# A change to a kernel

A Trainium2 kernel in raw Bass. Each change is traced through the code before it is run; then its result is given, and at the end why.

## The inputs

From the reference program:

~~~python
D_MODEL = 1024
BATCH = 1
SEQ = 1024
DEPTH = 1
CHUNK = 64
MEM_LEN = 256
CONV_WIDTH = D_MODEL // 2
CONV_K = 3
SB_HEADS = 8
SB_HEAD_DIM = 64
SB_WIDTH = SB_HEADS * SB_HEAD_DIM
MIX_WIDTH = CONV_WIDTH + SB_WIDTH
Q_BLOCK = 128
XA_HEADS = 4
XA_HEAD_DIM = D_MODEL // XA_HEADS
XA_WIDTH = XA_HEADS * XA_HEAD_DIM
N_EXPERTS = 32
TOP_K = 4
D_EXPERT = D_MODEL
SWIGLU_ALPHA = 1.702
SWIGLU_LIMIT = 7.0
MOE_BLOCK = 128
EPS = 1e-6
kernel_name = "hybrid_shortconv_stickbreaking_memxattn_moe"
_drawn_inputs = setup_inputs
def setup_inputs(seed: int = 0) -> dict:
    key = jax.random.key(seed)
    ks = jax.random.split(key, 24)
    f32 = jnp.float32
    L = DEPTH
    def nrm(k, shape, scale):
        return jax.random.normal(k, shape, f32) * scale
    def gain(k, shape):
        return 1.0 + 0.05 * jax.random.normal(k, shape, f32)
    return {
        "x": nrm(ks[0], (BATCH, SEQ, D_MODEL), 1.0),
        "mem": nrm(ks[1], (BATCH, MEM_LEN, D_MODEL), 1.0),
        "g_mix": gain(ks[2], (L, D_MODEL)),
        "w_in": nrm(ks[3], (L, D_MODEL, 3 * MIX_WIDTH), D_MODEL ** -0.5),
        "w_conv": nrm(ks[4], (L, CONV_K, CONV_WIDTH), CONV_K ** -0.5),
        "g_conv_out": gain(ks[5], (L, CONV_WIDTH)),
        "g_sb_out": gain(ks[6], (L, SB_WIDTH)),
        "w_out": nrm(ks[7], (L, MIX_WIDTH, D_MODEL), MIX_WIDTH ** -0.5),
        "g_xattn": gain(ks[8], (L, D_MODEL)),
        "g_mem": gain(ks[9], (L, D_MODEL)),
        "w_xq": nrm(ks[10], (L, D_MODEL, XA_WIDTH), D_MODEL ** -0.5),
        "w_xkv": nrm(ks[11], (L, D_MODEL, 2 * XA_WIDTH), D_MODEL ** -0.5),
        "w_xo": nrm(ks[12], (L, XA_WIDTH, D_MODEL), XA_WIDTH ** -0.5),
        "g_ffn": gain(ks[13], (L, D_MODEL)),
        "w_router": nrm(ks[14], (L, D_MODEL, N_EXPERTS), D_MODEL ** -0.5),
        "b_router": nrm(ks[15], (L, N_EXPERTS), 0.01),
        "w_gate_up": nrm(ks[16], (L, N_EXPERTS, D_MODEL, 2 * D_EXPERT), D_MODEL ** -0.5),
        "b_gate_up": nrm(ks[17], (L, N_EXPERTS, 2 * D_EXPERT), 0.01),
        "w_down": nrm(ks[18], (L, N_EXPERTS, D_EXPERT, D_MODEL), D_EXPERT ** -0.5),
        "b_down": nrm(ks[19], (L, N_EXPERTS, D_MODEL), 0.01),
        "g_final": gain(ks[20], (D_MODEL,)),
    }
def setup_inputs(seed=0):
    import zlib
    import numpy as np
    out = dict(_drawn_inputs(seed))
    spreads = {}
    factors = {'g_xattn': 4.876,
     'g_mem': 3.705,
     'b_router': 11.936,
     'b_gate_up': 33.683,
     'b_down': 39.054}
    for name, (base, spread) in spreads.items():
        noise = np.random.default_rng([zlib.crc32(name.encode()), seed]).standard_normal(out[name].shape)
        drawn = base * np.exp(spread * noise) if base else spread * noise
        out[name] = __import__('jax').numpy.asarray(drawn.astype(out[name].dtype))
    for name, factor in factors.items():
        out[name] = (out[name] * factor).astype(out[name].dtype)
    return out
~~~

## The kernel

This version passes the check below. Parts that the changes do not touch are left out, as marked.

~~~python
from contextlib import ExitStack
import concourse.bass as bass
from concourse import mybir
f32 = mybir.dt.float32
f32r = mybir.dt.float32r
bf16 = mybir.dt.bfloat16
i32 = mybir.dt.int32
u32 = mybir.dt.uint32
ALU = mybir.AluOpType
ACT = mybir.ActivationFunctionType
AX = mybir.AxisListType.X
P = 128
# ... lines 13 to 20 left out
NE, TOPK = 32, 4
# ... lines 22 to 27 left out
RAW = 4
UNIT = 2048
# ... lines 30 to 45 left out
class Ring:
    def __init__(self, nc, ctx, units):
        self.nc, self.units = nc, units
        self.raw = ctx.enter_context(nc.sbuf_tensor("w_raw", [P, RAW, UNIT], f32))
        self.ready = [ctx.enter_context(nc.semaphore(f"w_loaded{s}")) for s in range(RAW)]
        self.hi_done = ctx.enter_context(nc.semaphore("w_hi_done"))
        self.lo_done = ctx.enter_context(nc.semaphore("w_lo_done"))
    def load(self, sp, n):
        if n >= len(self.units):
            return
        if n >= RAW:
            sp.wait_ge(self.lo_done, n - RAW + 1)
        ap = self.units[n]
        dst = self.raw[:, n % RAW, :].rearrange("p (k c) -> p k c", k=ap.shape[1])
        sp.dma_start(dst, ap).then_inc(self.ready[n % RAW], 16)
    def hi(self, act, n, dst):
        act.wait_ge(self.ready[n % RAW], 16 * (n // RAW + 1))
        self.nc.scalar.copy(dst, self.raw[:, n % RAW, :]).then_inc(self.hi_done, 1)
    def lo(self, dve, n, hi, dst):
        dve.wait_ge(self.hi_done, n + 1)
        self.nc.vector.tensor_tensor(dst, self.raw[:, n % RAW, :], hi.bitcast(f32),
                                     ALU.subtract).then_inc(self.lo_done, 1)
# ... lines 68 to 71 left out
class RowNorm:
    def __init__(self, nc, ctx, name, src, ready, gain, gain_ready, ident, eps, banks, dest, hn_free=None, scratch=None):
# ... lines 74 to 81 left out
        self.sumsq_done, self.rms_done, self.inv_done, self.rows_done, self.turned, self.hi_done, \
            self.lo_done = [ctx.sem(f"{name}_{s}") for s in
# ... lines 84 to 108 left out
    def pe_turn(self, pe, t):
        pe.wait_ge(self.rows_done, t + 1)
        nb = len(self.banks)
        for q in range(2):
            n = 2 * t + q
            if n >= nb:
                pe.wait_ge(self.lo_done, n - nb + 1)
# ... lines 116 to 127 left out
    def dve_lo(self, dve, t):
        for q in range(2):
            hi, lo = self.dest(t, q)
            dve.wait_ge(self.hi_done, 2 * t + q + 1)
            self.nc.vector.tensor_tensor(lo, self.bank(t, q), hi.bitcast(f32),
                                         ALU.subtract).then_inc(self.lo_done, 1)
class Kit:
    pass
def constants(nc, ctx, k):
    def sb(name, shape, dt=f32):
        return ctx.enter_context(nc.sbuf_tensor(name, shape, dt))
# ... lines 139 to 142 left out
    made = ctx.enter_context(nc.semaphore("consts_made"))
# ... lines 144 to 155 left out
def stage_projections(nc, k, x, g_mix, w_conv):
    with Stage(nc) as ctx:
        def sb(name, shape, dt=f32):
            return ctx.enter_context(nc.sbuf_tensor(name, shape, dt))
# ... lines 160 to 162 left out
        w_hi, w_lo = sb("p_whi", [P, SL, UNIT], f32r), sb("p_wlo", [P, SL, UNIT], f32r)
# ... lines 164 to 201 left out
        with nc.Block() as block:
            @block.sync
            def _(sp):
                sp.dma_start(gain, gain_row(g_mix)).then_inc(g_in, 16)
                for t in range(TT):
# ... lines 207 to 210 left out
                    if t == 1:
# ... lines 212 to 215 left out
                        for n in range(RAW):
                            k.ring.load(sp, n)
                for n in range(RAW, 12 + RAW):
                    k.ring.load(sp, n)
                sp.wait_ge(wc_in, 48)
            @block.scalar
            def _(act):
# ... lines 223 to 227 left out
                for n in range(SL):
                    k.ring.hi(act, n, w_hi[:, n, :])
                g = 0
                for n in range(12):
# ... lines 232 to 245 left out
                    if n + SL < 12:
                        act.wait_ge(mm_done, unit_end[n])
                        k.ring.hi(act, n + SL, w_hi[:, n % SL, :])
            @block.vector
            def _(dve):
# ... lines 251 to 255 left out
                for n in range(SL):
                    k.ring.lo(dve, n, w_hi[:, n, :], w_lo[:, n, :])
                dve.wait_ge(wc_in, 48)
                g = steps = 0
                for n in range(12):
# ... lines 261 to 291 left out
                    if n + SL < 12:
                        k.ring.lo(dve, n + SL, w_hi[:, n % SL, :], w_lo[:, n % SL, :])
            @block.tensor
            def _(pe):
                for t in range(TT):
                    norm.pe_turn(pe, t)
                pe.wait_ge(norm.lo_done, 2 * TT)
                for g, (n, kind, f, th) in enumerate(groups):
                    if g == 0 or groups[g - 1][0] != n:
                        pe.wait_ge(k.ring.lo_done, n + 1)
# ... lines 302 to 316 left out
def stage_stick(nc, k):
    with Stage(nc) as ctx:
        def sb(name, shape, dt=f32):
            return ctx.enter_context(nc.sbuf_tensor(name, shape, dt))
# ... lines 321 to 335 left out
        NS, ZB = len(steps), 5
# ... lines 337 to 344 left out
        with nc.Block() as block:
            @block.gpsimd
            def _(pool):
                nc.gpsimd.memset(neg_ones[:, :], -1.0).then_inc(made, 1)
                nc.gpsimd.memset(mask[:, :], 0.0).then_inc(made, 1)
                pool.wait_ge(made, 2)
                nc.gpsimd.affine_select(out=neg_tri[:, :], in_=neg_ones[:, :], compare_op=ALU.is_ge, fill=0.0,
                                        base=0, pattern=[[-1, P]], channel_multiplier=1).then_inc(made, 1)
                nc.gpsimd.affine_select(out=mask[:, :], in_=mask[:, :], compare_op=ALU.is_ge, fill=-1e30,
                                        base=-1, pattern=[[1, P]], channel_multiplier=-1).then_inc(made, 1)
                for n, (pair, T, j, h, c0, first, final) in enumerate(steps):
                    if final:
                        continue
                    pool.wait_ge(sp_done, n + 1)
                    if n >= 4:
                        pool.wait_ge(cum_done, n - 1)
                    new, old = later[:, h, j % 2, :], later[:, h, (j + 1) % 2, :]
                    if first:
                        nc.gpsimd.tensor_copy(new[:, c0:N], S[:, n % 3, c0:N]).then_inc(later_done, 1)
                        continue
                    p0 = max(0, (j + 1) * P - T * N)
                    pool.wait_ge(later_done, later_count[n - 2])
                    nc.gpsimd.tensor_tensor(new[:, p0:N], old[:, p0:N], S[:, n % 3, p0:N], ALU.add
                                            ).then_inc(later_done, 1)
                    if p0 > c0:
                        nc.gpsimd.tensor_copy(new[:, c0:p0], S[:, n % 3, c0:p0]).then_inc(later_done, 1)
            @block.tensor
            def _(pe):
                pe.wait_ge(made, 4)
                for i in range(NS + 4):
                    if i < NS:
                        pair, T, j, h, c0, first, final = steps[i]
                        if i >= ZB:
                            pe.wait_ge(a_done, i - ZB + 1)
                        r = slice(64 * h, 64 * h + 64)
                        diag = j >= 4 * T
                        last = nc.tensor.matmul(z(i)[:, c0:N], k.k[r, pair, j * P:(j + 1) * P],
                                                k.q[r, pair, T * N + c0:(T + 1) * N], start=True, stop=True)
                        if diag:
                            last = nc.tensor.matmul(z(i)[:, c0:c0 + P], k.ident_bf[:, :], mask[:, :],
                                                    start=False, stop=True, skip_group_check=True)
                        last.then_inc(z_done, 1)
                    n = i - 3
                    if 0 <= n < NS:
                        pair, T, j, h, c0, first, final = steps[n]
                        pe.wait_ge(sp_done, n + 1)
                        last = nc.tensor.matmul(z(n)[:, c0:N], neg_tri[:, :], S[:, n % 3, c0:N], start=False,
                                                stop=True, skip_group_check=True)
                        if not first:
                            p0 = max(0, (j + 1) * P - T * N)
                            pe.wait_ge(later_done, later_count[n - 2])
                            last = nc.tensor.matmul(z(n)[:, p0:N], neg_ones[:, :], later[:, h, (j + 1) % 2, p0:N],
                                                    start=False, stop=True, skip_group_check=True)
                        last.then_inc(cum_done, 1)
                    n = i - 4
                    if 0 <= n < NS:
                        pair, T, j, h, c0, first, final = steps[n]
                        unit = pair * 2 + T
                        if first and unit >= 2:
                            pe.wait_ge(o_done, unit - 1)
                        pe.wait_ge(a_done, n + 1)
                        nc.tensor.matmul(ps[64 * h:64 * h + 64, o_bank(n), c0:N],
                                         k.v[:, j, (2 * pair + h) * HD:(2 * pair + h + 1) * HD],
                                         A[:, n % 3, c0:N], start=first, stop=final,
# ... lines 409 to 414 stand in the diff
                        act.wait_ge(z_done, i + 1)
                        if i >= 3:
                            act.wait_ge(l_done, i - 2)
                        nc.scalar.activation(E[:, i % 3, c0:N], z(i)[:, c0:N], ACT.Exp).then_inc(e_done, 1)
                    n = i - 1
                    if 0 <= n < NS:
                        c0 = steps[n][4]
                        act.wait_ge(cap_done, n + 1)
                        if n >= 3:
                            act.wait_ge(sp_done, n - 2)
                        nc.scalar.activation(L[:, n % 3, c0:N], E[:, n % 3, c0:N], ACT.Ln, bias=1.0
                                             ).then_inc(l_done, 1)
                    n = i - 4
                    if 0 <= n < NS:
                        c0 = steps[n][4]
                        act.wait_ge(cum_done, n + 1)
                        if n >= 3:
                            act.wait_ge(av_done, n - 2)
                        nc.scalar.activation(A[:, n % 3, c0:N], z(n)[:, c0:N], ACT.Exp).then_inc(a_done, 1)
            @block.vector
            def _(dve):
                for i in range(NS + 6):
                    if i < NS:
                        c0 = steps[i][4]
                        dve.wait_ge(e_done, i + 1)
                        nc.vector.tensor_scalar(E[:, i % 3, c0:N], E[:, i % 3, c0:N], 2.0 ** 60, None, ALU.min
                                                ).then_inc(cap_done, 1)
                    n = i - 1
                    if 0 <= n < NS:
                        c0 = steps[n][4]
                        dve.wait_ge(l_done, n + 1)
                        if n >= 3:
                            dve.wait_ge(cum_done, n - 2)
                            dve.wait_ge(later_done, max(1, later_count[n - 3]))
                        nc.vector.tensor_tensor(S[:, n % 3, c0:N], z(n)[:, c0:N], L[:, n % 3, c0:N], ALU.max
                                                ).then_inc(sp_done, 1)
                    n = i - 6
                    if 0 <= n < NS and steps[n][6] and steps[n][3] == 1:
                        pair, T = steps[n][0:2]
                        dve.wait_ge(av_done, n + 1)
                        nc.vector.tensor_copy(k.o[:, pair, T * N:(T + 1) * N], ps[:, o_bank(n), :]
                                              ).then_inc(o_done, 1)
def stage_mixer_norms(nc, k, g_conv, g_sb):
    with Stage(nc) as ctx:
        def sb(name, shape, dt=f32):
            return ctx.enter_context(nc.sbuf_tensor(name, shape, dt))
        def sem(name):
            return ctx.sem(name)
        ps = k.ps
        ones, blk = sb("mn_ones", [P, P]), sb("mn_blocks", [P, P])
        sq = sb("mn_sq", [P, 2, N])
        root, inv = sb("mn_root", [P, 2, N]), sb("mn_inv", [P, 2, N])
        out = sb("mn_out", [P, 2, N])
        gt = sb("mn_gain", [P, 8])
        made, g_in, sq_done, ss_done, root_done, inv_done, out_done, hi_done, lo_done = (
            sem("mn_" + s) for s in ("made", "g_in", "sq", "ss", "root", "inv", "out", "hi", "lo"))
        jobs = []
        for th in range(2):
            jobs.append(([(k.y, f) for f in range(4)], th, ones, CW, 0))
        for pair in range(4):
            for th in range(2):
# ... lines 476 to 482 left out
        with nc.Block() as block:
# ... lines 484 to 535 left out
            def _(dve):
                dve.wait_ge(g_in, 32)
                for ji, (tiles, th, _, _, base) in enumerate(jobs):
# ... lines 539 to 543 left out
                    for m, (src, f) in enumerate(tiles):
                        n = out_at[ji] + m
                        if n >= 2:
                            dve.wait_ge(lo_done, n - 1)
# ... lines 548 to 552 left out
                        nc.vector.tensor_tensor(k.act_lo[:, base + m, cols], out[:, n % 2, :],
                                                k.act_hi[:, base + m, cols].bitcast(f32), ALU.subtract
                                                ).then_inc(lo_done, 1)
def stage_memory(nc, k, mem, g_mem, first_unit):
    with Stage(nc) as ctx:
        def sb(name, shape, dt=f32):
            return ctx.enter_context(nc.sbuf_tensor(name, shape, dt))
# ... lines 560 to 563 left out
        w_hi, w_lo = sb("m_whi", [P, SL, UNIT], f32r), sb("m_wlo", [P, SL, UNIT], f32r)
# ... lines 565 to 572 left out
        with nc.Block() as block:
            @block.sync
            def _(sp):
# ... lines 576 to 578 left out
                for n in range(first_unit + RAW, first_unit + 8 + RAW):
                    k.ring.load(sp, n)
            @block.scalar
            def _(act):
# ... lines 583 to 587 left out
                for n in range(SL):
                    k.ring.hi(act, first_unit + n, w_hi[:, n, :])
                for n in range(8):
# ... lines 591 to 598 left out
                    if n + SL < 8:
                        k.ring.hi(act, first_unit + n + SL, w_hi[:, n % SL, :])
            @block.vector
            def _(dve):
# ... lines 603 to 607 left out
                for n in range(8):
                    if n >= SL:
                        dve.wait_ge(mm_done, 2 * (n - SL) + 2)
                    k.ring.lo(dve, first_unit + n, w_hi[:, n % SL, :], w_lo[:, n % SL, :])
            @block.tensor
            def _(pe):
                for t in range(2):
                    norm.pe_turn(pe, t)
                pe.wait_ge(norm.lo_done, 4)
                for n in range(8):
                    pe.wait_ge(k.ring.lo_done, first_unit + n + 1)
# ... lines 619 to 633 left out
def stage_residual(nc, k, name, x_from, x_to, gain_ap, first_unit, router=None):
    with Stage(nc) as ctx:
        def sb(nm, shape, dt=f32):
            return ctx.enter_context(nc.sbuf_tensor(f"{name}_{nm}", shape, dt))
# ... lines 638 to 640 left out
        w_hi, w_lo = sb("whi", [P, 4, UNIT], f32r), sb("wlo", [P, 4, UNIT], f32r)
# ... lines 642 to 659 left out
        with nc.Block() as block:
            @block.sync
            def _(sp):
# ... lines 663 to 668 left out
                for n in range(first_unit + RAW, first_unit + 4 + RAW):
                    k.ring.load(sp, n)
# ... lines 671 to 687 left out
            def _(act):
                for n in range(4):
                    k.ring.hi(act, first_unit + n, w_hi[:, n, :])
                for t in range(TT + 1):
# ... lines 692 to 695 left out
                    elif t:
                        for q in range(2):
# ... lines 698 to 700 left out
                            nc.scalar.copy(ht[:, (t - 1) % 2, 4 * q:4 * q + 4, :], norm.bank(t - 1, q)
                                           ).then_inc(norm.lo_done, 1)
            @block.vector
            def _(dve):
                for n in range(4):
                    k.ring.lo(dve, first_unit + n, w_hi[:, n, :], w_lo[:, n, :])
# ... lines 707 to 725 left out
            def _(pe):
                pe.wait_ge(k.ring.lo_done, first_unit + 4)
                for t in range(TT + 2):
# ... lines 729 to 742 left out
                    if router is not None and t >= 2:
                        if t == 2:
                            pe.wait_ge(r_in, 32)
                        pe.wait_ge(norm.lo_done, 2 * (t - 1))
# ... lines 747 to 750 left out
def stage_cross(nc, k, first_unit):
    with Stage(nc) as ctx:
        def sb(nm, shape, dt=f32):
            return ctx.enter_context(nc.sbuf_tensor(f"x_{nm}", shape, dt))
# ... lines 755 to 758 left out
        w_hi, w_lo = sb("whi", [P, SL, UNIT], f32r), sb("wlo", [P, SL, UNIT], f32r)
# ... lines 760 to 763 left out
        mm_done, evac, sc_done, max_done, nm_done, exp_done, inv_done, p_done, turned, pt_done, o_done, \
            hi_done, lo_done = (sem(s) for s in ("mm", "evac", "sc", "max", "nm", "exp", "inv", "p", "turned",
# ... lines 766 to 769 left out
        with nc.Block() as block:
            @block.sync
            def _(sp):
                for n in range(first_unit + RAW, first_unit + 4 + RAW):
                    k.ring.load(sp, n)
            @block.scalar
            def _(act):
                for n in range(SL):
                    k.ring.hi(act, first_unit + n, w_hi[:, n, :])
                for n in range(4):
# ... lines 780 to 784 left out
                    if n + SL < 4:
                        k.ring.hi(act, first_unit + n + SL, w_hi[:, n % SL, :])
# ... lines 787 to 814 left out
            def _(dve):
                for n in range(4):
                    if n >= SL:
                        dve.wait_ge(mm_done, 4 * (n - SL + 1))
                    k.ring.lo(dve, first_unit + n, w_hi[:, n % SL, :], w_lo[:, n % SL, :])
                for i in range(NSX + 2):
# ... lines 821 to 832 left out
                    if 0 <= n < NSX and n % 4 == 3:
                        u = n // 4
                        h, th = u // 2, u % 2
                        for d in range(2):
# ... lines 837 to 839 left out
                            nc.vector.tensor_tensor(k.act_lo[:, 2 * h + d, c], ps[:, g % 4, :],
                                                    k.act_hi[:, 2 * h + d, c].bitcast(f32), ALU.subtract
                                                    ).then_inc(lo_done, 1)
            @block.tensor
            def _(pe):
                for n in range(4):
                    pe.wait_ge(k.ring.lo_done, first_unit + n + 1)
# ... lines 847 to 858 left out
                for i in range(NSX + 2):
# ... lines 860 to 877 left out
                    if 0 <= n < NSX and n % 4 == 3:
# ... lines 879 to 881 left out
                        for d in range(2):
                            g = 2 * u + d
                            if g >= 4:
                                pe.wait_ge(lo_done, g - 3)
# ... lines 886 to 890 left out
def stage_routing(nc, k):
    with Stage(nc) as ctx:
        def sb(nm, shape, dt=f32):
            return ctx.enter_context(nc.sbuf_tensor(f"r_{nm}", shape, dt))
# ... lines 895 to 1035 left out
                step(V.tensor_scalar(fields[:, 3:4], t32[:, 0:1], float(NBLK - 1), None, ALU.add))
                step(V.tensor_copy(fields[:, 4:5], end_i[:, NE - 1:NE]))
                step(V.tensor_scalar(fields[:, 5:6], end_b[:, NE - 1:NE], -1.0, float(USED), ALU.mult, ALU.add))
                step(V.tensor_copy(fi[:, :], fields[:, :]), "fields")
                dve.wait_ge(mm_done, 3)
                step(V.memset(k.rows[:, USED:NBLK + 1], 0))
                step(V.tensor_copy(k.rows[:, 0:USED], ps[:, 2, 0:USED]))
                dve.wait_ge(mm_done, 4)
                step(V.tensor_copy(k.sel[:, :], ps[0:3 * NE, 3, 0:P]))
            @block.tensor
            def _(pe):
                pe.wait_ge(made, 7)
                pe.wait_ge(v, marks["member"])
                m = member[:, :, :].rearrange("p t e -> p (t e)")
                nc.tensor.matmul(ps[:, 0, 0:TT * NE], upper[:, :], m, start=True, stop=True).then_inc(mm_done, 1)
                nc.tensor.matmul(ps[:, 1, 0:TT * NE], ones[:, :], m, start=True, stop=True).then_inc(mm_done, 1)
                pe.wait_ge(v, marks["in_blk"])
                for q in range(Q):
                    last = nc.tensor.matmul(ps[:, 2, 0:64], in_off[:, q, :], in_blk[:, q, :], start=(q == 0),
                                            stop=(q == Q - 1))
                last.then_inc(mm_done, 1)
                pe.wait_ge(v, marks["ie3"])
                nc.tensor.transpose(ps[0:3 * NE, 3, 0:P], ie3[:, :, :].rearrange("p a e -> p (a e)"), k.ident[:, :]
                                    ).then_inc(mm_done, 1)
            @block.scalar
            def _(act):
                act.wait_ge(v, marks["rel"])
                nc.scalar.activation(ex[:, :, :], rel[:, :, :], ACT.Exp).then_inc(ex_done, 1)
            @block.sync
            def _(sp):
                sp.wait_ge(v, marks["fields"])
                sp.dma_start(k.table_dram, fi[:, :]).then_inc(table_io, 16)
                sp.wait_ge(table_io, 16)
                sp.dma_start(k.table[0:1, :], k.table_dram.rearrange("(o i) f -> o (i f)", o=1)).then_inc(table_io, 16)
                sp.wait_ge(table_io, 32)
def split_biases(nc, bias, b_gate_up, b_down):
    with Stage(nc) as ctx:
        def sb(nm, dt):
            return ctx.enter_context(nc.sbuf_tensor(f"b_{nm}", [NE, 3 * D], dt))
        left, part = sb("left", f32), sb("part", bf16)
        b_in, step = (ctx.sem(f"b_{s}") for s in ("in", "step"))
        with nc.Block() as block:
            @block.sync
            def _(sp):
                sp.dma_start(left[:, 0:2 * D], b_gate_up[0]).then_inc(b_in, 16)
                sp.dma_start(left[:, 2 * D:3 * D], b_down[0]).then_inc(b_in, 16)
            @block.vector
            def _(dve):
                dve.wait_ge(b_in, 32)
                for p in range(3):
                    if p:
                        dve.wait_ge(step, 3 * p)
                    nc.vector.tensor_copy(part[:, :], left[:, :]).then_inc(step, 1)
                    dve.wait_ge(step, 3 * p + 1)
                    nc.vector.tensor_copy(bias[NE * p:NE * (p + 1), :], part[:, :]).then_inc(step, 1)
                    nc.vector.tensor_tensor(left[:, :], left[:, :], part[:, :], ALU.subtract).then_inc(step, 1)
E_FIELD, TWO_FIELD, B0_FIELD, B1_FIELD, N_FIELD, REST_FIELD = range(6)
def stage_experts(nc, k, w_gate_up, b_gate_up, w_down, b_down):
    with Stage(nc) as ctx:
        def sb(nm, shape, dt=f32):
            return ctx.enter_context(nc.sbuf_tensor(f"e_{nm}", shape, dt))
# ... lines 1097 to 1106 stand in the diff
        xg = sb("xg", [P, 2, D])
        ridx = sb("ridx", [P, 2], i32)
        y = sb("y", [P, 2, D])
        gt, up, sg = sb("gt", [P, 2, 2, 256]), sb("up", [P, 2, 2, 256]), sb("sg", [P, 2, 2, 256])
        sel = sb("sel", [3 * NE, P], bf16)
        zero = sb("zero", [P, D])
        zeroed, zero_made = sem("zeroed"), sem("zero_made")
        sp_passed, act_passed, pool_passed = sem("sp_passed"), sem("act_passed"), sem("pool_passed")
        w_in = [sem(f"w_in{s}") for s in range(NR)]
        hi_done, lo_done, chunk_done, up_free, y_free = (sem(s) for s in ("w_hi", "w_lo", "chunk", "up_free", "y_free"))
        g_done, u_done, sg_done, t_done, a_done = (sem(s) for s in ("gate", "up", "sigmoid", "prod", "act"))
        at_turned, at_hi, at_lo = sem("at_turned"), sem("at_hi"), sem("at_lo")
        x_in, ridx_done, xt_turned, xt_hi, xt_lo = (sem(s) for s in ("x_in", "ridx", "xt_turned", "xt_hi", "xt_lo"))
# ... lines 1120 to 1127 stand in the diff
            h = u % 2
            w = w_gate_up[0, bass.ds(e, 1)] if u < 8 else w_down[0, bass.ds(e, 1)]
            c = (u // 2) if u < 8 else (u - 8) // 2
            return w.rearrange("o (k p) n -> (o p) k n", p=P)[:, 4 * h:4 * h + 4, c * N:(c + 1) * N]
        def load(sp, e, u):
            sp.dma_start(raw(u).rearrange("p (k c) -> p k c", k=4), weights(e, u)).then_inc(w_in[u % NR], 16)
# ... lines 1134 to 1140 stand in the diff
            nc.vector.tensor_tensor(w_lo[:, u % NS, :], raw(u), w_hi[:, u % NS, :].bitcast(f32), ALU.subtract
                                    ).then_inc(lo_done, 1)
        def x_bank(q):
            return ps[:, 6 + q % 2, :].rearrange("p (k b c) -> p k b c", k=2, b=2)
        def a_bank(c):
            return ps[:, 4 + c % 2, :].rearrange("p (k b c) -> p k b c", k=2, b=2)
        def x_hi_part(act, j, q):
            act.wait_ge(xt_turned, 4 * j + q + 1)
            nc.scalar.copy(x_hi[:, 2 * q:2 * q + 2, :, :], x_bank(q)).then_inc(xt_hi, 1)
        def x_lo_part(dve, j, q):
            dve.wait_ge(xt_hi, 4 * j + q + 1)
            nc.vector.tensor_tensor(x_lo[:, 2 * q:2 * q + 2, :, :], x_bank(q),
                                    x_hi[:, 2 * q:2 * q + 2, :, :].bitcast(f32), ALU.subtract).then_inc(xt_lo, 1)
        def a_hi_part(act, i, c):
            act.wait_ge(at_turned, 4 * i + c + 1)
            nc.scalar.copy(a_hi[:, 2 * c:2 * c + 2, :, :], a_bank(c)).then_inc(at_hi, 1)
        def a_lo_part(dve, i, c):
            dve.wait_ge(at_hi, 4 * i + c + 1)
            nc.vector.tensor_tensor(a_lo[:, 2 * c:2 * c + 2, :, :], a_bank(c),
                                    a_hi[:, 2 * c:2 * c + 2, :, :].bitcast(f32), ALU.subtract).then_inc(at_lo, 1)
        def x_turn(pe, j, q):
            if q == 0:
                pe.wait_ge(x_in, 32 * (j + 1))
            pe.wait_ge(xt_lo, 4 * j + q + 1)
            for kk in range(2):
                for b in range(2):
                    c = (2 * q + kk) * P
                    last = nc.tensor.transpose(x_bank(q)[:, kk, b, :], xg[:, b, c:c + P], k.ident[:, :])
            last.then_inc(xt_turned, 1)
        def fetch_rows(pool, j):
            b0 = field(pool, j, B0_FIELD, NBLK - 2)
            nc.gpsimd.tensor_copy(ridx[:, :], k.rows[:, bass.ds(b0, 2)]).then_inc(ridx_done, 1)
            pool.wait_ge(ridx_done, j + 1)
            pool.sem_inc(pool_passed, 1)
            for b in range(2):
                nc.gpsimd.indirect_dma_start(
                    out=xg[:, b, :], out_offset=None, in_=k.h_rows,
                    in_offset=bass.IndirectOffsetOnAxis(ap=ridx[:, b:b + 1], axis=0)).then_inc(x_in, 16)
        def part_products(pe, c, b, ks, start, stop_bias):
            src_hi, src_lo = (x_hi, x_lo) if c < 4 else (a_hi, a_lo)
            out = ps[:, 2 * (c % 2) + b, :]
            for kk in ks:
                u = 2 * c + kk // 4
                cols = slice((kk % 4) * N, (kk % 4 + 1) * N)
                last = mm3(nc, out, src_hi[:, kk, b, :], src_lo[:, kk, b, :], w_hi[:, u % NS, cols],
                           w_lo[:, u % NS, cols], start and kk == ks[0], False)
            if stop_bias:
                last = nc.tensor.matmul(out, sel[:, :], bias[:, c * N:(c + 1) * N], start=False, stop=True)
            return last
        with nc.Block() as block:
            @block.sync
            def _(sp):
                e0 = field(sp, 0, E_FIELD, NE - 1)
                for u in range(NR):
                    load(sp, e0, u)
                sp.wait_ge(zero_made, 1)
                rest = sp.value_load(k.table[0:1, REST_FIELD:REST_FIELD + 1], min_val=1, max_val=USED - 1)
                with sp.Fori(0, rest) as b:
                    sp.dma_start(k.y_rows[bass.ds((USED - 1) - b, 1)].rearrange("o p n -> (o p) n"), zero[:, :]).then_inc(zeroed, 16)
                items = sp.value_load(k.table[0:1, N_FIELD:N_FIELD + 1], min_val=1, max_val=48)
                with sp.Fori(0, items) as i:
                    e = field(sp, i, E_FIELD, NE - 1)
                    e_next = field(sp, i + 1, E_FIELD, NE - 1)
                    for u in range(NU):
                        sp.wait_ge(lo_done, NU * i + u + 1)
# ... lines 1206 to 1212 stand in the diff
            @block.gpsimd
            def _(pool):
                nc.gpsimd.memset(zero[:, :], 0.0).then_inc(zero_made, 1)
                fetch_rows(pool, 0)
                items = pool.value_load(k.table[0:1, N_FIELD:N_FIELD + 1], min_val=1, max_val=48)
                with pool.Fori(0, items) as i:
                    pool.wait_ge(xt_turned, 4 * i + 4)
                    fetch_rows(pool, i + 1)
                    for c in range(4):
                        pool.wait_ge(sg_done, 4 * i + c + 1)
                        pool.wait_ge(t_done, 4 * i + c + 1)
                        nc.gpsimd.tensor_tensor(gt[:, c % 2, :, :], up[:, c % 2, :, :], sg[:, c % 2, :, :], ALU.mult
                                                ).then_inc(a_done, 1)
                pool.wait_ge(x_in, items * 32 + 32)
# ... lines 1227 to 1256 stand in the diff
                            act.wait_ge(y_stored, 32 * i)
                        nc.scalar.copy(y[:, :, (c - 4) * N:(c - 3) * N], pgu(c)).then_inc(y_free, 1)
                        if c == 5:
                            act.wait_ge(y_free, 2 * i + 4)
                            b0 = field(act, i, B0_FIELD, NBLK - 2)
                            b1 = field(act, i, B1_FIELD, NBLK - 1)
                            act.dma_start(k.y_rows[bass.ds(b0, 1)].rearrange("o p n -> (o p) n"), y[:, 0, :]
# ... lines 1264 to 1271 stand in the diff
            def _(dve):
                V = nc.vector
# ... lines 1274 to 1283 stand in the diff
                        n = 4 * i + c + 1
                        dve.wait_ge(chunk_done, 6 * i + c + 1)
                        bank = pgu(c)
                        V.tensor_scalar(gt[:, c % 2, :, :], bank[:, :, 0:N:2], LIMIT, None, ALU.min).then_inc(g_done, 1)
                        V.tensor_scalar(up[:, c % 2, :, :], bank[:, :, 1:N:2], LIMIT, -LIMIT, ALU.min, ALU.max
                                        ).then_inc(up_free, 1)
                        dve.wait_ge(up_free, n)
# ... lines 1291 to 1315 stand in the diff
                    x_turn(pe, 0, q)
                items = pe.value_load(k.table[0:1, N_FIELD:N_FIELD + 1], min_val=1, max_val=48)
                with pe.Fori(0, items) as i:
                    two = field(pe, i, TWO_FIELD, 1)
                    def products(c, ks, start, stop):
                        with pe.If(two > 0):
                            part_products(pe, c, 1, ks, start, stop)
                        return part_products(pe, c, 0, ks, start, stop)
                    def act_turn(c):
                        pe.wait_ge(a_done, 4 * i + c + 1)
                        if c >= 2:
                            pe.wait_ge(at_lo, 4 * i + c - 1)
                        for kk in range(2):
                            for b in range(2):
                                last = nc.tensor.transpose(a_bank(c)[:, kk, b, :], gt[:, c % 2, b, kk * P:(kk + 1) * P],
                                                           k.ident[:, :])
                        last.then_inc(at_turned, 1)
                    def parts_ready(u):
                        pe.wait_ge(lo_done, NU * i + u + 1)
                    for c in range(4):
                        if c == 0:
                            pe.wait_ge(xt_lo, 4 * i + 6)
                            pe.wait_ge(sel_done, i + 1)
                        if c < 2:
                            pe.wait_ge(y_free, 2 * i + c + 1)
                        else:
                            pe.wait_ge(up_free, 4 * i + c - 1)
                        parts_ready(2 * c + 1)
                        products(c, list(range(KT)), True, True).then_inc(chunk_done, 1)
                        if c >= 1:
                            act_turn(c - 1)
                    x_turn(pe, i + 1, 0)
                    x_turn(pe, i + 1, 1)
                    pe.wait_ge(up_free, 4 * i + 3)
                    pe.wait_ge(at_lo, 4 * i + 3)
                    parts_ready(9)
                    products(4, list(range(6)), True, False)
                    act_turn(3)
                    x_turn(pe, i + 1, 2)
                    x_turn(pe, i + 1, 3)
                    pe.wait_ge(up_free, 4 * i + 4)
                    parts_ready(10)
                    products(5, list(range(4)), True, False)
                    pe.wait_ge(at_lo, 4 * i + 4)
                    products(4, [6, 7], False, True).then_inc(chunk_done, 1)
                    parts_ready(11)
                    products(5, [4, 5, 6, 7], False, True).then_inc(chunk_done, 1)
def stage_combine(nc, k, x_from, g_final, out):
    with Stage(nc) as ctx:
        def sb(nm, shape, dt=f32):
            return ctx.enter_context(nc.sbuf_tensor(f"c_{nm}", shape, dt))
        def sem(nm):
            return ctx.sem(f"c_{nm}")
        GB, XB = 8, 3
        got = sb("got", [P, GB, D])
        xt, gain, junk, stat = sb("xt", [P, XB, D]), sb("gain", [P, D]), sb("junk", [P, D]), sb("stat", [P, 3, TT])
        row_in = [sem(f"row_in{i}") for i in range(GB)]
        x_in = [sem(f"x_in{i}") for i in range(XB)]
        g_in, added, sumsq, root, inv, scaled = (sem(s) for s in ("g_in", "added", "sumsq", "root", "inv", "scaled"))
        stored = [sem(f"stored{i}") for i in range(XB)]
        Q = TT * TOPK
        with nc.Block() as block:
# ... lines 1378 to 1434 left out
def program(nc, x, mem, g_mix, w_in, w_conv, g_conv_out, g_sb_out, w_out, g_xattn, g_mem, w_xq, w_xkv, w_xo,
# ... lines 1436 to 1443 left out
    w_in_units = cols(w_in, 3 * D)
# ... lines 1445 to 1451 left out
    with ExitStack() as ctx:
        def sb(scope, name, shape, dt=f32):
            return scope.enter_context(nc.sbuf_tensor(name, shape, dt))
# ... lines 1455 to 1461 left out
        k.ring = Ring(nc, ctx, units)
# ... lines 1463 to 1488 left out
_INS = ["x", "mem", "g_mix", "w_in", "w_conv", "g_conv_out", "g_sb_out", "w_out", "g_xattn", "g_mem", "w_xq", "w_xkv",
# ... lines 1490 to 1510 left out
~~~

## The check

Each version is built for the chip and then run in the instruction-level simulator with its race detector on. The run must end, and the outputs must be finite and agree with the reference within bounds. A version can fail by a data race, a semaphore race, a deadlock, NaN or inf, wrong values, a read of memory that it has not written, or a refusal by the build. The simulator fills memory that was never written with NaN and refuses most reads of bytes that still belong to an earlier tile.

## Change 1, to the kernel above

~~~diff
--- before.py
+++ after.py
@@ -409,6 +409,7 @@
                                          skip_group_check=True).then_inc(av_done, 1)
             @block.scalar
             def _(act):
+                nc.scalar.preload_act_table_set("natural_log_exp_and_others")
                 for i in range(NS + 4):
                     if i < NS:
                         c0 = steps[i][4]
@@ -1097,10 +1098,9 @@
         def sem(nm):
             return ctx.sem(f"e_{nm}")
         ps = k.ps
-        NR, NS, NU = 6, 4, 12
+        NR, NS, NU = RAW, 6, 12
         bias = sb("bias", [3 * NE, 3 * D], bf16)
         split_biases(nc, bias, b_gate_up, b_down)
-        raw2 = sb("raw2", [P, 2, UNIT])
         w_hi, w_lo = sb("whi", [P, NS, UNIT], f32r), sb("wlo", [P, NS, UNIT], f32r)
         x_hi, x_lo = sb("xhi", [P, KT, 2, P], f32r), sb("xlo", [P, KT, 2, P], f32r)
         a_hi, a_lo = sb("ahi", [P, KT, 2, P], f32r), sb("alo", [P, KT, 2, P], f32r)
@@ -1120,8 +1120,7 @@
         y_done, sel_done = sem("y"), sem("sel")
         y_stored = sem("y_stored")
         def raw(u):
-            s = u % NR
-            return k.ring.raw[:, s, :] if s < RAW else raw2[:, s - RAW, :]
+            return k.ring.raw[:, u % NR, :]
         def field(eng, i, f, top):
             return eng.value_load(k.table[0:1, bass.ds(i * 8 + f, 1)], min_val=0, max_val=top)
         def weights(e, u):
@@ -1134,7 +1133,7 @@
         def pgu(c):
             return ps[:, 2 * (c % 2):2 * (c % 2) + 2, :]
         def split_hi(act, i, u):
-            act.wait_ge(w_in[u % NR], 16 * (2 * i + u // NR + 1))
+            act.wait_ge(w_in[u % NR], 16 * (NU // NR * i + u // NR + 1))
             nc.scalar.copy(w_hi[:, u % NS, :], raw(u)).then_inc(hi_done, 1)
         def split_lo(dve, i, u):
             dve.wait_ge(hi_done, NU * i + u + 1)
@@ -1206,7 +1205,7 @@
                         v_ = u + NR
                         load(sp, e if v_ < NU else e_next, v_ % NU)
                 for s in range(NR):
-                    sp.wait_ge(w_in[s], items * 32 + 16)
+                    sp.wait_ge(w_in[s], items * (16 * (NU // NR)) + 16)
                     sp.sem_inc(sp_passed, 1)
                 sp.wait_ge(zeroed, rest * 16)
                 sp.sem_inc(sp_passed, 1)
@@ -1227,30 +1226,30 @@
                 pool.sem_inc(pool_passed, 1)
             @block.scalar
             def _(act):
-                for q in range(4):
-                    x_hi_part(act, 0, q)
+                nc.scalar.preload_act_table_set("sigmoid_and_others")
                 for u in range(NS):
                     split_hi(act, 0, u)
+                    if u == 1:
+                        for q in range(4):
+                            x_hi_part(act, 0, q)
                 items = act.value_load(k.table[0:1, N_FIELD:N_FIELD + 1], min_val=1, max_val=48)
                 with act.Fori(0, items) as i:
                     for c in range(4):
                         act.wait_ge(g_done, 4 * i + c + 1)
                         nc.scalar.activation(sg[:, c % 2, :, :], gt[:, c % 2, :, :], ACT.Sigmoid, scale=ALPHA
                                              ).then_inc(sg_done, 1)
-                        if c < 3:
-                            for u in (2 * c + 4, 2 * c + 5):
-                                act.wait_ge(chunk_done, 6 * i + c + 1)
-                                split_hi(act, i, u)
                         if c >= 1:
                             a_hi_part(act, i, c - 1)
+                        if c < 3:
+                            split_hi(act, i, 2 * c + 6)
+                            split_hi(act, i, 2 * c + 7)
                     x_hi_part(act, i + 1, 0)
                     x_hi_part(act, i + 1, 1)
-                    act.wait_ge(chunk_done, 6 * i + 4)
-                    split_hi(act, i, 10)
+                    split_hi(act, i, 12)
                     a_hi_part(act, i, 3)
                     x_hi_part(act, i + 1, 2)
                     x_hi_part(act, i + 1, 3)
-                    split_hi(act, i, 11)
+                    split_hi(act, i, 13)
                     for c in (4, 5):
                         act.wait_ge(chunk_done, 6 * i + c + 1)
                         if c == 4:
@@ -1264,8 +1263,8 @@
                                           ).then_inc(y_stored, 16)
                             act.dma_start(k.y_rows[bass.ds(b1, 1)].rearrange("o p n -> (o p) n"), y[:, 1, :]
                                           ).then_inc(y_stored, 16)
-                        split_hi(act, i, 2 * c + 4)
-                        split_hi(act, i, 2 * c + 5)
+                        split_hi(act, i, 2 * c + 6)
+                        split_hi(act, i, 2 * c + 7)
                 act.wait_ge(y_stored, items * 32)
                 act.sem_inc(act_passed, 1)
             @block.vector
@@ -1274,10 +1273,11 @@
                 V.memset(ps[:, 0:4, :], 0.0).then_inc(y_free, 2)
                 V.memset(ps[:, 6:8, :], 0.0).then_inc(xt_lo, 2)
                 V.tensor_copy(sel[:, :], k.sel[:, 0:1].broadcast_to((3 * NE, P))).then_inc(sel_done, 1)
-                for q in range(4):
-                    x_lo_part(dve, 0, q)
                 for u in range(NS):
                     split_lo(dve, 0, u)
+                    if u == 1:
+                        for q in range(4):
+                            x_lo_part(dve, 0, q)
                 items = dve.value_load(k.table[0:1, N_FIELD:N_FIELD + 1], min_val=1, max_val=48)
                 with dve.Fori(0, items) as i:
                     for c in range(4):
@@ -1291,25 +1291,25 @@
                         dve.wait_ge(g_done, n)
                         V.scalar_tensor_tensor(out=up[:, c % 2, :, :], in0=up[:, c % 2, :, :], scalar=1.0,
                                                in1=gt[:, c % 2, :, :], op0=ALU.add, op1=ALU.mult).then_inc(t_done, 1)
-                        if c < 3:
-                            split_lo(dve, i, 2 * c + 4)
-                            split_lo(dve, i, 2 * c + 5)
                         if c >= 1:
                             a_lo_part(dve, i, c - 1)
+                        if c < 3:
+                            split_lo(dve, i, 2 * c + 6)
+                            split_lo(dve, i, 2 * c + 7)
                     x_lo_part(dve, i + 1, 0)
                     x_lo_part(dve, i + 1, 1)
-                    split_lo(dve, i, 10)
+                    split_lo(dve, i, 12)
                     a_lo_part(dve, i, 3)
                     x_lo_part(dve, i + 1, 2)
                     x_lo_part(dve, i + 1, 3)
-                    split_lo(dve, i, 11)
+                    split_lo(dve, i, 13)
                     for c in (4, 5):
                         dve.wait_ge(chunk_done, 6 * i + c + 1)
                         if c == 5:
                             V.tensor_copy(sel[:, :], k.sel[:, bass.ds(i + 1, 1)].broadcast_to((3 * NE, P))
                                           ).then_inc(sel_done, 1)
-                        split_lo(dve, i, 2 * c + 4)
-                        split_lo(dve, i, 2 * c + 5)
+                        split_lo(dve, i, 2 * c + 6)
+                        split_lo(dve, i, 2 * c + 7)
             @block.tensor
             def _(pe):
                 for q in range(4):
~~~

### Trace

1. The hunks, in order.
   - stage_stick scalar: adds `preload_act_table_set("natural_log_exp_and_others")`.
   - stage_experts sizes: NR goes 6→4 (RAW), NS 4→6, NU stays 12. raw2 is dropped and w_hi and w_lo grow.
   - raw(u): always `k.ring.raw[:, u % NR, :]`.
   - split_hi: the wait becomes `16 * (NU // NR * i + u // NR + 1)`, on w_in.
   - SP tail: waits for `items * (16 * (NU // NR)) + 16` on each w_in.
   - ACT: a preload of the sigmoid set, six prologue splits with the x parts after u = 1, loop splits 6..17 instead of 4..15, and the chunk_done waits before splits removed.
   - DVE: the same reordering for split_lo, x_lo_part and a_lo_part.

2. Table preloads. Both names are sets that the Trainium skill lists in its ScalarE page: the first holds exp and ln, the second sigmoid, and copy is filler in every set. Each call precedes the stage's activations on the same engine and names no buffer. The stick stage uses Exp and Ln, the expert stage Sigmoid and copies. No value changes by this.

3. Space. One w buffer is 6 * 2048 * 4 = 48 KiB, so the pair takes 96 KiB, was 64. raw2 was 16 KiB, so the net growth is 16 KiB. Printed expert residents are: ring raw 32, w 96, x parts 16, a parts 16, xg 8, y 8, gt/up/sg 12, zero 4, bias 6, sel 0.25, about 198 KiB. The program-wide buffers that remain live are in lines left out, so the total cannot be formed. The Trainium skill's SBUF page gives about 208 KiB usable. The printed lines show no overflow.

4. Slot arithmetic across items. 12 % 4 = 0 and 12 % 6 = 0, so unit 12i+u lies in raw slot u % 4 and w slot u % 6 for every i. Global unit 12i+u is the (3i + u//4 + 1)-th load of its raw slot. The new wait is 16 times that. Example: i = 1, u = 6, slot 2: 16 * (3+1+1) = 80, the fifth load of slot 2 (units 2, 6, 10, 14, 18). This agrees.

5. Does the removed chunk_done wait let ACT overwrite w_hi under a matmul? At c = 0 ACT does split 6 into slot 0, read by chunk 0. ACT first waits `g_done, 4 * i + c + 1`. That increment comes from DVE's tensor_scalar, which stands behind `dve.wait_ge(chunk_done, 6 * i + c + 1)`. So chunk 0 has completed. For c = 2, splits 10 and 11 replace 4 and 5, read by chunk 2; same chain. Splits 12 and 13 replace 6 and 7, read by chunk 3; g_done 4i+4 was waited at c = 3. Splits 14 and 15 replace 8 and 9 behind chunk_done 6i+5, and 16 and 17 replace 10 and 11 behind 6i+6. DVE waits chunk_done itself before each. DVE's own earlier reads of w_hi are covered as the chunk waited lo_done. Closed.

6. Prologue. SP issues loads 0..3. ACT splits 0 and 1, then takes x_hi_part 0..3; DVE does the matching work. PE's x_turn(0,0) and (0,1) need xt_lo 1 and 2, given by the memset; turns 2 and 3 need xt_lo 3 and 4, from DVE's x_lo_part 0 and 1. These need x_hi 0 and 1, which follow only ACT's splits 0 and 1. No cycle. ACT split 4 waits w_in[0] ≥ 32. SP enters its loop after the zero-row stores have been issued, waits lo_done 1, and loads unit 4. Split 5 similarly needs lo_done 2. Both arrive.

7. A middle trip, i with a successor. SP issues for u = 0..11 the load of v_ = u+4, that is 4..15, where 12..15 are units 0..3 of the next item. ACT in trip i splits 6..17. Splits 16 and 17 are units 4 and 5 of the next item. Their loads are issued by SP in trip i+1 at u = 0 and 1, after `lo_done` 12(i+1)+1 and +2. Those are DVE's splits 12 and 13, done earlier in trip i. So in a middle trip ACT gets its data. Load 16 overwrites raw slot 0 after the low part of unit 12 was taken, and no two loads of one slot are in flight together.

8. PE order within a trip. `parts_ready(2 * c + 1)` for c = 3 needs lo_done 12i+8, unit 7, split after chunk 0. parts_ready(9) needs unit 9, split after chunk 1; parts_ready(11) needs unit 11, after chunk 2. ACT's a_hi_part(c-1) stands before the splits of c and needs act_turn(c-1), which follows products(c) already seen through g_done. x turns 0 and 1 follow act_turn(2). DVE mirrors this. No cycle.

9. The last trip, i = items−1. Does anything load units 16 and 17 there? SP loads reach only v_ = 15. Totals on w_in[0]: one prologue load plus three per trip (v_ = 4, 8, 12), that is 16 * (3 * items + 1). ACT's `split_hi(act, i, 2 * c + 6)` at c = 5 is u = 16, slot 0, waiting 16 * (3 * (items−1) + 4 + 1) = 16 * (3 * items + 2).

10. Check with items = 1. Loads on slot 0 are units 0, 4, 8, 12, so w_in[0] ends at 64; ACT's split 16 waits 80. With items = 48 the end value is 2320 and the wait 2336. The wait is short by 16 for any count. SP's tail waits for items * 48 + 16, satisfied by the existing loads, and adds none; no other printed queue increments w_in. Before the change, splits ended at 15 while loads ended at 17, so the wait was met. Now the prefetch of the splits is deeper than that of the loads.

11. Consequences. ACT stays at that wait, never reaching `act.sem_inc(act_passed, 1)`. DVE's split_lo for u = 16 waits hi_done 12i+17 and stays too. The block cannot end, and stage_combine never begins.

12. Weighing. Slot reuse, the riskiest possible race, is closed by g_done behind chunk_done. Space has a small remaining doubt. The missing load for unit 16 in the last trip is certain on every schedule and for every item count. The forecast is a run that stops with ACT waiting on w_in[0].

Verdict before the run: it deadlocks (chance of passing: 3 in 100).

### Result

The version deadlocked.

~~~text
DeadlockException: Deadlock detected!
simulate(): machine quiescent with 8 timeline(s) still parked — deadlock:
  The program has branches, so an instruction said to be still to come may never run.
  Core 0: ACT is stuck at I-9254 (TensorCopy, kernel.py:1137): e_w_in0 (Sem214) is 1552 and must be >= 1568. Everything found on this core that adds to it has run; SP I-8925 (DMACopy, kernel.py:1132) is the last in program order.
  Core 0: SP is stuck at I-9947 (EventSemaphore, just before kernel.py:1389): barrier_Pool_Activation_PE_DVE_SP_release (Sem97) is 0 and must be >= 1. PL I-9950 (EventSemaphore, just before kernel.py:41) would add 4, but comes 1 instruction after I-9949, where PL is stuck; 1 more instruction would add to it.
  Core 0: DVE is stuck at I-9430 (TensorTensor, kernel.py:1140): e_w_hi (Sem218) is 388 and must be >= 389. ACT I-9122 (TensorCopy, kernel.py:1137) adds 1 on each pass of its loop, and ACT is stuck in that loop at I-9254; 11 more instructions would add to it.
  Core 0: PE is stuck at I-9943 (EventSemaphore): barrier_Pool_Activation_PE_DVE_SP_release (Sem97) is 0 and must be >= 1. PL I-9950 (EventSemaphore, just before kernel.py:41) would add 4, but comes 1 instruction after I-9949, where PL is stuck; 1 more instruction would add to it.
  Core 0: PL is stuck at I-9949 (EventSemaphore, just before kernel.py:41): barrier_Pool_Activation_PE_DVE_SP
~~~

## Trying a fix

Steps 9 and 10 found this fault. ACT's 1568 is 16 * (3 * 32 + 2), split 16 with items = 32; e_w_in0's 1552 is 16 * (3 * 32 + 1). DVE's 389 is that split's hi_done. Unit 17 lacks its load too. SP must supply both after its loop.

~~~diff
--- before.py
+++ after.py
@@ -1205,6 +1205,10 @@
                         v_ = u + NR
                         load(sp, e if v_ < NU else e_next, v_ % NU)
+                e_last = field(sp, items, E_FIELD, NE - 1)
+                for u in range(NS - NR):
+                    sp.wait_ge(lo_done, items * NU + u + 1)
+                    load(sp, e_last, u + NR)
                 for s in range(NR):
-                    sp.wait_ge(w_in[s], items * (16 * (NU // NR)) + 16)
+                    sp.wait_ge(w_in[s], items * (16 * (NU // NR)) + (32 if s < NS - NR else 16))
                     sp.sem_inc(sp_passed, 1)
                 sp.wait_ge(zeroed, rest * 16)
~~~

Slots 0 and 1 each gain one load, issued after the low parts of units 12 and 13, so w_in[0] and w_in[1] reach items * 48 + 32, as splits 16 and 17 and the SP tail require. The table entry at items is already read as e_next. No buffer grows. The remaining risks are one more SP register value and a fault in stage_combine, which never ran; both seem small. Chance of passing: 88 in 100.

The patched version passed the check.

The pass confirms that the two loads end the deadlock, that the extra value on SP builds, and that stage_combine then runs; the patched version was not run on a chip. The patch cures the fault and keeps the deeper splits. Its cost is two more loads per run than change 1 issues; they feed splits 16 and 17 of the last trip, whose data is never multiplied. Leaving out splits 16 and 17 on ACT and DVE in the last trip would be another place to mend.

## Why change 1 failed

The rule comes from the code and the message: a wait above the sum of all increments never ends. Before the change the loads ran six units ahead and the splits four, so each last split had its load. With `NR, NS, NU = RAW, 6, 12` the order is reversed. A chip running these instructions would hang too (not run).

The trace in hindsight. The forecast was right. Step 9 decided it, by setting the last load v_ = 15 against the split of unit 16, and step 10's formulas held at 32 items. Step 3 left the space total open because program-wide buffers stand in left-out lines; the version reached the simulator, so the build's space check was met. Step 5's slot reuse and step 8's order are supported by the runs: 31 full trips and ten splits of the last passed before the stop, and the patched version, which keeps those lines, passed the check.

To carry over. When a change alters how far a consumer runs ahead across loop trips, compare the last trip's deepest consumer index with the producer's deepest index, and each final wait with the total of all increments; a middle trip hides the shortfall because the next trip supplies it.
